# A change to a kernel

A Trainium2 kernel in raw Bass. Each change is traced through the code before it is run; then its result is given, and at the end why.

## The inputs

From the reference program:

~~~python
D_MODEL = 1024
BATCH = 1
SEQ = 256
DEPTH = 1
CHUNK = 64
Q_BLOCK = 2 * CHUNK
SB_HEADS = 8
SB_HEAD_DIM = 64
SB_WIDTH = SB_HEADS * SB_HEAD_DIM
SSM_GROUP = 16
SSM_WIDTH = 512
SSM_GROUPS = SSM_WIDTH // SSM_GROUP
SSM_STATE = 64
PLE_DIM = 256
N_EXPERTS = 32
TOP_K = 4
D_FF = D_MODEL
SWIGLU_LIMIT = 7.0
SWIGLU_ALPHA = 1.702
MOE_BLOCK = 256
EPS = 1e-6
IN_COLS = 3 * SB_WIDTH + SSM_WIDTH + 2 * D_MODEL
kernel_name = "hybrid_stickbreak_s5_moe_ple"
_drawn_inputs = setup_inputs
def setup_inputs(seed: int = 0) -> dict:
    key = jax.random.key(seed)
    ks = iter(jax.random.split(key, 40))
    f32 = jnp.float32
    L = DEPTH
    def nrm(shape, scale):
        return jax.random.normal(next(ks), shape, f32) * scale
    def gain(shape):
        return 1.0 + 0.05 * jax.random.normal(next(ks), shape, f32)
    n_idx = jnp.arange(SSM_STATE, dtype=f32)
    return {
        "x": nrm((BATCH, SEQ, D_MODEL), 1.0),
        "p": nrm((DEPTH, BATCH, SEQ, PLE_DIM), 1.0),
        "g_mix": gain((L, D_MODEL)),
        "w_in": nrm((L, D_MODEL, IN_COLS), D_MODEL ** -0.5),
        "g_q": gain((L, SB_HEAD_DIM)),
        "g_k": gain((L, SB_HEAD_DIM)),
        "w_attn_branch": nrm((L, SB_WIDTH, D_MODEL), SB_WIDTH ** -0.5),
        "a_re": -0.5 + nrm((L, SSM_GROUPS, SSM_STATE), 0.01),
        "a_im": math.pi * n_idx + nrm((L, SSM_GROUPS, SSM_STATE), 0.01),
        "log_dt": jax.random.uniform(next(ks), (L, SSM_GROUPS), f32,
                                     math.log(1e-3), math.log(1e-1)),
        "b_re": nrm((L, SSM_GROUPS, SSM_STATE, SSM_GROUP), (2 * SSM_GROUP) ** -0.5),
        "b_im": nrm((L, SSM_GROUPS, SSM_STATE, SSM_GROUP), (2 * SSM_GROUP) ** -0.5),
        "c_re": nrm((L, SSM_GROUPS, SSM_GROUP, SSM_STATE), (2 * SSM_STATE) ** -0.5),
        "c_im": nrm((L, SSM_GROUPS, SSM_GROUP, SSM_STATE), (2 * SSM_STATE) ** -0.5),
        "d_skip": gain((L, SSM_WIDTH)),
        "w_glu": nrm((L, SSM_WIDTH, 2 * D_MODEL), SSM_WIDTH ** -0.5),
        "b_glu": nrm((L, 2 * D_MODEL), 0.01),
        "w_out": nrm((L, D_MODEL, D_MODEL), D_MODEL ** -0.5),
        "g_ffn": gain((L, D_MODEL)),
        "w_router": nrm((L, D_MODEL, N_EXPERTS), D_MODEL ** -0.5),
        "b_router": nrm((L, N_EXPERTS), 0.01),
        "w_up": nrm((L, N_EXPERTS, D_MODEL, 2 * D_FF), D_MODEL ** -0.5),
        "b_up": nrm((L, N_EXPERTS, 2 * D_FF), 0.01),
        "w_down": nrm((L, N_EXPERTS, D_FF, D_MODEL), D_FF ** -0.5),
        "b_down": nrm((L, N_EXPERTS, D_MODEL), 0.01),
        "g_ple_gate": gain((L, D_MODEL)),
        "w_ple_gate": nrm((L, D_MODEL, D_MODEL), D_MODEL ** -0.5),
        "w_ple_proj": nrm((L, PLE_DIM, D_MODEL), PLE_DIM ** -0.5),
        "g_ple_post": gain((L, D_MODEL)),
    }
def setup_inputs(seed=0):
    import zlib
    import numpy as np
    out = dict(_drawn_inputs(seed))
    spreads = {}
    factors = {'g_q': 2.717,
     'g_k': 3.195,
     'a_re': 8.0,
     'b_re': 3.043,
     'b_im': 3.704,
     'b_glu': 5.382,
     'b_up': 8.0,
     'b_down': 8.0,
     'g_ple_gate': 6.874}
    for name, (base, spread) in spreads.items():
        noise = np.random.default_rng([zlib.crc32(name.encode()), seed]).standard_normal(out[name].shape)
        drawn = base * np.exp(spread * noise) if base else spread * noise
        out[name] = __import__('jax').numpy.asarray(drawn.astype(out[name].dtype))
    for name, factor in factors.items():
        out[name] = (out[name] * factor).astype(out[name].dtype)
    return out
~~~

## The kernel

This version passes the check below. Parts that the changes do not touch are left out, as marked.

~~~python
from contextlib import ExitStack
import concourse.bass as bass
from concourse import mybir
P = 128
HALF = P // 2
BANK = 512
NBANKS = 8
F32 = mybir.dt.float32
BF16 = mybir.dt.bfloat16
I32 = mybir.dt.int32
ALU = mybir.AluOpType
ACT = mybir.ActivationFunctionType
# ... lines 13 to 51 left out
def hybrid_layer(nc, x, p, g_mix, w_in, g_q, g_k, w_attn, a_re, a_im, log_dt, b_re, b_im, c_re, c_im, d_skip,
                 w_glu, b_glu, w_out, g_ffn, w_router, b_router, w_up, b_up, w_down, b_down,
                 g_ple_gate, w_ple_gate, w_ple_proj, g_ple_post, out):
    _, SEQ, D = x.shape
# ... lines 56 to 59 left out
    E = w_router.shape[2]
# ... lines 61 to 70 left out
    with ExitStack() as ctx:
        def sem(name):
            return ctx.enter_context(nc.semaphore(name))
        def sb(name, cols, dt=F32):
            return ctx.enter_context(nc.sbuf_tensor(name, [P, cols], dt))
        PLACES, PLACE = 9, 4096
# ... lines 77 to 88 left out
        bank = [ctx.enter_context(nc.psum_tensor(f"bank{i}", [P, BANK], F32)) for i in range(NBANKS)]
# ... lines 90 to 205 left out
        names = ("x_in_0 x_in_1 half_in gain_mix_in params_in later_in dt_in bc_in ident_set odd_set b_zero x_sq x_ms x_root x_normal dt_rows angle_set "
# ... lines 207 to 211 left out
                 "pt_full pt_set pp_full pp_set gt_full gt_set bias_full bias_add head_read early_half late_0 late_1 late_2 xt3_late xt3_again xt3_again_set gate_set gw_sum gm_sum gp_full gp_read pg_sum x3_set x3_sq x3_ms x3_root xt3_full xt3_set pg_full "
                 "pg_sig fin_set stored dve_step act_step pool_step").split()
        S = {n: sem(n) for n in names}
# ... lines 215 to 227 left out
        READ = {c: sem(f"read{c}") for c in (0, 1, 2, 4)} | {3: M["up_u"], 5: M["y_full"]}
# ... lines 229 to 252 left out
        OVER = [spot(E - 1, c) for c in range(PER_EXPERT)]
        GSIG = place(OVER[3])[:, 0:TB * D].rearrange("p (t d) -> p t d", t=TB)
# ... lines 255 to 257 left out
        KEPT = [place(OVER[2])[:, 512 * i:512 * (i + 1)] for i in range(4, 8)]
# ... lines 259 to 264 left out
        def expert_source(e, c, n=1):
            one = slice(e, e + 1) if isinstance(e, int) else bass.ds(e, 1)
# ... lines 267 to 285 left out
        def turn_tables(eng, st, lo, n, tmp_at):
            def tt(*a):
                return st.link(eng.tensor_tensor(*a))
            tiles = slice(lo, lo + n)
# ... lines 290 to 311 left out
        GX, UG, UU, WTB, ATB, YB = 0, 1, 2, 3, 4, 5
        SCATTER = (6, 7, WTB, ATB)
        SCATTER_LAST = (UU, WTB, ATB, YB)
        XT3B = (GX, 6, 7, UG)
        EMBED = (6, 7, YB, WTB)
        BIAS = (GX, ATB, 6, 7)
        PARTS = [(0, slice(0, 512), GX), (0, slice(512, D), 6), (1, slice(0, 512), 7), (1, slice(512, 768), UG),
                 (1, slice(768, D), UU)]
        FIRST_PARTS = [(0, slice(0, 512)), (0, slice(512, D)), (1, slice(512, D)), (1, slice(0, 256)), (1, slice(256, 512))]
# ... lines 321 to 331 left out
        def _(sp):
# ... lines 333 to 400 left out
            def load_piece(n, like, c):
                if isinstance(n, int) and (n, c) == (1, 3):
# ... lines 403 to 405 left out
                if isinstance(n, int) and (n, c) in HALVES:
                    for h, sem in enumerate((S[HALVES[n, c]], arrived[spot(n, c)])):
                        if h == 1 and n == 1:
                            left(n, c)
                        cols = slice(h * PLACE // 2, (h + 1) * PLACE // 2)
                        sp.dma_start(place(spot(n, c))[:, cols], expert_source(n, c)[:, cols]).then_inc(sem, 16)
# ... lines 412 to 442 left out
            def store(run):
                for i, (t, cols) in enumerate((FIRST_PARTS, [part[0:2] for part in PARTS])[run]):
                    sp.wait_ge(S["fin_set"], len(PARTS) * run + i + 1)
                    sp.dma_start(out[0, t * P:(t + 1) * P, cols], GSIG[:, t, cols]).then_inc(S["stored"], 16)
# ... lines 447 to 459 left out
        def _(pool):
# ... lines 461 to 495 left out
            for g in range(4):
                rows = slice(E * g, E * (g + 1))
# ... lines 498 to 519 left out
            for g in range(4):
                rows = slice(E * g, E * (g + 1))
# ... lines 522 to 536 left out
        def _(act):
# ... lines 538 to 621 left out
            for g in range(4):
                rows = slice(E * g, E * (g + 1))
# ... lines 624 to 628 left out
            def squared(t, cols, to):
                act.activation(JUNK[:, cols], X2[:, t, cols], ACT.Square,
# ... lines 631 to 638 left out
            def cast_first(i, h):
# ... lines 640 to 645 left out
                cols = slice(512 * h, 512 * (h + 1))
                act.activation(XB[0][:, i, cols], XN[:, 0, cols], ACT.Copy).then_inc(S["cast_first_set"], 1)
# ... lines 648 to 655 left out
            squared(0, slice(0, 512), 4)
            released(act, "outc")
            squared(0, slice(512, D), 2)
            normal(0)
            wait_full(act, "outc")
            cast_first(0, 0)
            cast_first(0, 1)
            act.wait_ge(S["prod_read"], 4)
            squared(1, slice(512, D), 3)
            cast_first(1, 0)
            released(act, "out3")
            squared(1, slice(0, 256), 6)
            cast_first(1, 1)
            cast_first(2, 0)
            cast_first(2, 1)
            released(act, "out4")
            squared(1, slice(256, 512), 7)
            normal(1)
            cast(0)
            act.wait_ge(S["top_set"], 1)
            for t in range(TB):
                act.activation(GATES[:, t, :], LOGIT[:, t, 0:E], ACT.Exp, bias=NTOP[:, t:t + 1]).then_inc(S["exp_set"], 1)
            cast(1)
            cast(2)
            def embeddings():
                act.wait_ge(S["pt_full"], 1)
                act.activation(PT_IN, pairs(bank[YB][:, :], PLE // P), ACT.Copy).then_inc(S["pt_set"], 1)
                act.wait_ge(S["gt_full"], 1)
                act.activation(GT, bank[ATB][:, 0:SEQ].rearrange("p (t n) -> p t n", t=TB),
                               ACT.Copy).then_inc(S["gt_set"], 1)
                for c in range(2):
                    act.wait_ge(S["pp_full"], TB * (c + 1))
                    for t in range(TB):
                        at = EMBED[TB * c + t]
                        act.activation(PLEV[:, t, 512 * c:512 * (c + 1)], bank[at][:, :], ACT.Copy)
                        act.activation(bank[at][:, :], bank[at][:, :], ACT.Square,
                                       accum_out=PSQ[:, TB * c + t:TB * c + t + 1]).then_inc(S["pp_set"], 1)
            def expert(m, n):
                act.wait_ge(m["g_set"], n + 1)
                act.activation(ACTS[:, 2, :], ACTS[:, 0, :], ACT.Sigmoid, scale=ALPHA).then_inc(m["sig_set"], 1)
                act.wait_ge(m["at_full"], n + 1)
                act.activation(ACTT, pairs(bank[ATB][:, :], WT), ACT.Copy).then_inc(m["at_set"], 1)
                act.wait_ge(m["y_full"], n + 1)
                act.activation(Y, bank[YB][:, :], ACT.Copy).then_inc(m["y_set"], 1)
            act.activation(TABLE, SSQ[:, 0:1], ACT.Sigmoid)
            with act.Fori(0, ASIDE) as e:
                expert(M, e)
            embeddings()
            expert(M, ASIDE)
            act.wait_ge(S["pp_ms"], 1)
            act.activation(PRT, PSQ[:, 0:TB], ACT.Sqrt).then_inc(S["pp_root"], 1)
            with act.Fori(ASIDE + 1, E) as e:
                expert(M, e)
            act.wait_ge(S["flag_set"], 1)
            crowd = act.value_load(flag[0:1, 0:1], min_val=0, max_val=SEQ)
            act.wait_ge(S["gate_gain_in"], 16)
            for i in (1, 3):
                act.wait_ge(S["xt3_full"], 3 + i // 2)
                for k in (2 * i, 2 * i + 1):
                    last = act.activation(XT3[:, k, :], bank[XT3B[i]][:, SEQ * (k % 2):SEQ * (k % 2 + 1)], ACT.Copy,
                                          scale=GPLE[:, k:k + 1])
                last.then_inc(S["xt3_late"], 1)
            def squares(run):
                for t in range(TB):
                    act.wait_ge(S["x3_set"], TB * run + t + 1)
                    act.activation(X3_SQ[:, t, :], X2[:, t, :], ACT.Square, accum_out=SSQ[:, 4 + t:5 + t]).then_inc(S["x3_sq"], 1)
                act.wait_ge(S["x3_ms"], 2 * run + 1)
                act.activation(RSTD[:, 4:6], SSQ[:, 4:6], ACT.Sqrt).then_inc(S["x3_root"], 1)
                act.wait_ge(S["x3_ms"], 2 * run + 2)
            def keep(i, full_by, at):
                act.wait_ge(S["gp_full"], full_by)
                act.activation(KEPT[i], bank[at][:, :], ACT.Copy).then_inc(S["gp_read"], 1)
            def gated(i):
                t, cols = FIRST_PARTS[i]
                act.wait_ge(S["pg_sum"], i + 1)
                act.activation(GSIG[:, t, cols], GSIG[:, t, cols], ACT.Sigmoid,
                               scale=RSTD[:, 4 + t:5 + t]).then_inc(S["pg_sig"], 1)
            squares(0)
            keep(0, 1, GX)
            gated(0)
# ... lines 736 to 744 stand in the diff
                        expert(M, E + e * PASSES + j)
                squares(1)
                for i, (t, cols, at) in enumerate(PARTS):
                    act.wait_ge(S["pg_full"], i + 1)
                    act.activation(GSIG[:, t, cols], bank[at][:, 0:cols.stop - cols.start], ACT.Sigmoid,
                                   scale=RSTD[:, 4 + t:5 + t]).then_inc(S["pg_sig"], 1)
        @block.vector
        def _(dve):
            st = Steps(dve, S["dve_step"])
            T = lambda i: S5[:, i, :]
            def ts(*a):
                return st.link(dve.tensor_scalar(*a))
            def tt(*a):
                return st.link(dve.tensor_tensor(*a))
            def stt(*a):
                return st.link(dve.scalar_tensor_tensor(*a))
            def mean_plus_eps(ap, n):
                return dve.tensor_scalar(ap, ap, 1.0 / n, EPS, ALU.mult, ALU.add)
            wait_full(dve, "gm")
            release(dve.tensor_copy(GMIX, ps("gm")[:, 0:DT]), "gm")
            dve.wait_ge(S["ident_set"], 1)
            for t in range(TB):
                dve.wait_ge(S["x_sq"], t + 1)
                mean_plus_eps(SSQ[:, t:t + 1], D).then_inc(S["x_ms"], 1)
                dve.wait_ge(S["x_root"], t + 1)
                st.link(dve.reciprocal(RSTD[:, t:t + 1], RSTD[:, t:t + 1]))
                dve.tensor_scalar(DIAG[:, t, :], ident[:, :], RSTD[:, t:t + 1], None, ALU.mult).then_inc(S["x_normal"], 1)
                if t == 0:
                    dve.wait_ge(S["dt_in"], 16)
                    dve.tensor_copy(PR[32:48, :].rearrange("p (q n) -> p q n", q=2),
                                    spread(LDT[32:48, :], N)).then_inc(S["dt_rows"], 1)
            released(dve, "gm")
            for t in range(TB):
                wait_full(dve, f"rs{t}")
                release(dve.tensor_copy(ROOTS[:, t, :], ps(f"rs{t}")[:, 0:P]), f"rs{t}")
                released(dve, f"rs{t}")
                for half in range(2):
                    job = f"ht{2 * t + half}"
                    wait_full(dve, job)
                    for k in range(4 * half, 4 * half + 4):
                        at = P * (k % 4)
                        last = dve.scalar_tensor_tensor(HT[:, k, t * P:(t + 1) * P], ps(job)[:, at:at + P], GMIX[:, k:k + 1],
                                                        ROOTS[:, t, :], ALU.mult, ALU.mult)
                    release(last, job)
            wait_full(dve, "par")
            release(dve.tensor_copy(PAR, ps("par")[:, 0:NPAR]), "par")
            released(dve, "par")
            def expm1(y, v, z):
                ts(z, v, 1.0 / 2 ** SQUARINGS, None, ALU.mult)
                ts(y, z, 1.0 / TAYLOR, 1.0, ALU.mult, ALU.add)
                for k in range(TAYLOR - 1, 1, -1):
                    stt(y, y, 1.0 / k, z, ALU.mult, ALU.mult)
                    ts(y, y, 1.0, None, ALU.add)
                tt(y, y, z, ALU.mult)
                for _ in range(SQUARINGS):
                    stt(y, y, 2.0, y, ALU.add, ALU.mult)
            LR, LI = PAR[:, P_ARE:P_ARE + TILES], PAR[:, P_AIM:P_AIM + TILES]
            expm1(T(0), PAR[:, P_LDT:P_LDT + TILES], T(1))
            ts(T(0), T(0), 1.0, None, ALU.add)
            tt(T(2), LR, T(0), ALU.mult)
            tt(T(3), LI, T(0), ALU.mult)
            expm1(T(4), T(2), T(1))
            ts(RHO, T(4), 1.0, None, ALU.add)
            ts(T(5), T(3), 1.0 / TWO_PI, None, ALU.mult)
            ts(T(5), T(5), ROUNDER, None, ALU.add)
            ts(T(5), T(5), -ROUNDER, None, ALU.add)
            stt(T(10), T(5), -TWO_PI_HI, T(3), ALU.mult, ALU.add)
            stt(T(10), T(5), -TWO_PI_MID, T(10), ALU.mult, ALU.add)
            stt(T(10), T(5), -TWO_PI_LO, T(10), ALU.mult, ALU.add)
            dve.tensor_scalar(T(10), T(10), PI_F32, -PI_F32, ALU.min, ALU.max).then_inc(S["angle_set"], 1)
            dve.wait_ge(S["sine_set"], 2)
            stt(T(14), T(13), -2.0, T(13), ALU.mult, ALU.mult)
            ts(AKC, T(14), 1.0, None, ALU.add)
            st.link(dve.tensor_copy(AKS, T(12)))
            dve.tensor_tensor(T(6), T(4), AKC, ALU.mult).then_inc(S["turn_set"], 1)
            dve.wait_ge(S["turn_set"], 1)
            tt(T(6), T(6), T(14), ALU.add)
            tt(T(7), RHO, T(12), ALU.mult)
# ... lines 823 to 952 left out
            def at(e):
                return slice(e, e + 1) if isinstance(e, int) else bass.ds(e, 1)
# ... lines 955 to 966 left out
            def add_output(job, t, cols):
                wait_full(dve, job)
                part = X2[:, t, cols]
                release(dve.tensor_tensor(part, part, ps(job)[:, 0:cols.stop - cols.start], ALU.add), job)
# ... lines 971 to 1024 left out
            add_output("out3", 1, slice(0, 256))
# ... lines 1026 to 1031 left out
            add_output("out4", 1, slice(256, 512))
# ... lines 1033 to 1043 left out
            dve.tensor_tensor(XS[:, 0:4, :], pairs(bank[GX][:, 0:4 * CAP], 4), spread(GFFN[:, 0:4], CAP),
# ... lines 1045 to 1055 left out
            def gathered(m, n):
                dve.wait_ge(m["gx_full"], n + 1)
                dve.tensor_tensor(XS, pairs(bank[GX][:, :], DT), spread(GFFN, CAP),
                                  ALU.mult).then_inc(m["xs_set"], 1)
            def activate(m, n):
                dve.wait_ge(m["up_g"], n + 1)
                dve.tensor_scalar(ACTS[:, 0, :], bank[UG][:, :], LIMIT, None, ALU.min).then_inc(m["g_set"], 1)
                dve.wait_ge(m["up_u"], n + 1)
                dve.tensor_scalar(ACTS[:, 1, :], bank[UU][:, :], LIMIT, -LIMIT, ALU.min, ALU.max).then_inc(m["dve_step"], 1)
                dve.wait_ge(m["dve_step"], n * 2 + 1)
                dve.scalar_tensor_tensor(ACTS[:, 1, :], ACTS[:, 1, :], 1.0, ACTS[:, 0, :], ALU.add,
                                         ALU.mult).then_inc(m["dve_step"], 1)
                dve.wait_ge(m["dve_step"], n * 2 + 2)
                dve.wait_ge(m["sig_set"], n + 1)
                dve.tensor_tensor(ACTS[:, 1, :], ACTS[:, 1, :], ACTS[:, 2, :], ALU.mult).then_inc(m["act_set"], 1)
            def weights_back(m, n):
                dve.wait_ge(m["wt_full"], n + 1)
                dve.tensor_copy(WSELT, bank[WTB][:, 0:SEQ].rearrange("p (t n) -> p t n", t=TB)).then_inc(m["wt_set"], 1)
            def turned_rows(banks):
                for i in banks:
                    last = dve.tensor_tensor(XT3[:, 2 * i:2 * i + 2, :], pairs(bank[XT3B[i]][:, :]),
                                             spread(GPLE[:, 2 * i:2 * i + 2], SEQ), ALU.mult)
                return last
            def add_up(m, n, last=False):
                for q in range(4):
                    t, c = divmod(q, 2)
                    dve.wait_ge(m["sc_full"], n * 4 + q + 1)
                    part = X2[:, t, 512 * c:512 * (c + 1)]
                    at = (SCATTER_LAST if last else SCATTER)[q]
                    dve.tensor_tensor(part, part, bank[at][:, :], ALU.add).then_inc(m["sc_add"], 1)
                    if last and c == 1:
                        dve.wait_ge(m["sc_add"], n * 4 + q + 1)
                        dve.memset(MARK, 0.0).then_inc(S["x3_set"], 1)
            def expert(m, n, last=False):
                if not last:
                    select(m, n + 1, SLOT[:, 0:CAP])
                select_weighted(m, n, SLOT[:, 0:CAP])
                activate(m, n)
                if not last:
                    gathered(m, n + 1)
                weights_back(m, n)
                if not last:
                    pick(m, n + 1)
                else:
                    dve.wait_ge(S["gate_gain_in"], 16)
                    for i in (0, 2):
                        dve.wait_ge(S["xt3_full"], 1 + i // 2)
                        turned_rows((i,)).then_inc(S["xt3_set"], 1)
                add_up(m, n, last)
            dve.wait_ge(S["exp_set"], TB)
            dve.wait_ge(S["chosen_set"], 2)
            tt(GATES, GATES, CHOSEN, ALU.mult)
            st.link(dve.tensor_reduce(SUM[:, 0:TB], GATES, AX, ALU.add))
            st.link(dve.reciprocal(SUM[:, 0:TB], SUM[:, 0:TB]))
            tt(GATES, GATES, spread(SUM[:, 0:TB], E), ALU.mult)
            dve.tensor_copy(GATES4.rearrange("p t (g e) -> p t g e", g=4),
                            GATES.unsqueeze(2).broadcast_to([P, TB, 4, E])).then_inc(S["gates_ready"], 1)
            rest(1)
            dve.wait_ge(S["cast_first_set"], 6)
            dve.wait_ge(S["cast_set"], 3)
            expert(M, 0)
            with dve.Fori(1, ASIDE) as e:
                expert(M, e)
            for q in range(4):
                t, c = divmod(q, 2)
                dve.wait_ge(S["bias_full"], q + 1)
                part = X2[:, t, 512 * c:512 * (c + 1)]
                dve.tensor_tensor(part, part, bank[BIAS[q]][:, :], ALU.add).then_inc(S["bias_add"], 1)
            expert(M, ASIDE)
            dve.wait_ge(S["pp_set"], 2 * TB)
            tt(PSQ[:, 0:TB], PSQ[:, 0:TB], PSQ[:, TB:2 * TB], ALU.add)
            mean_plus_eps(PSQ[:, 0:TB], D).then_inc(S["pp_ms"], 1)
            dve.wait_ge(S["pp_root"], 1)
            st.link(dve.reciprocal(PRT, PRT))
            dve.wait_ge(S["post_in"], 16)
            for t in range(TB):
                st.did(dve.scalar_tensor_tensor(PLEV[:, t, :], PLEV[:, t, :], PRT[:, t:t + 1], GPOST, ALU.mult, ALU.mult))
            st.settle()
            with dve.Fori(ASIDE + 1, E - 1) as e:
                expert(M, e)
            dve.wait_ge(S["flag_set"], 1)
            crowd = dve.value_load(flag[0:1, 0:1], min_val=0, max_val=SEQ)
            expert(M, E - 1, True)
            def mean_of_squares(run):
                dve.wait_ge(S["x3_sq"], TB * (run + 1))
                mean_plus_eps(SSQ[:, 4:6], D).then_inc(S["x3_ms"], 1)
# ... lines 1142 to 1152 stand in the diff
            dve.wait_ge(S["gm_sum"], 1)
            dve.tensor_tensor(GM_SUM[1], GM_SUM[0], gate_rows(0, 0), ALU.subtract).then_inc(S["gm_sum"], 1)
            mean_of_squares(0)
            dve.wait_ge(S["gm_sum"], 2)
            dve.tensor_tensor(GM_SUM[3], gate_rows(1, 0), GM_SUM[1], ALU.subtract).then_inc(S["gm_sum"], 1)
            dve.tensor_tensor(GM_SUM[2], gate_rows(0, 0), gate_rows(0, 1), ALU.subtract).then_inc(S["gm_sum"], 1)
            inverse_roots(0)
            dve.wait_ge(S["gp_read"], 1)
            dve.wait_ge(S["gp_full"], 2)
            dve.tensor_tensor(GSIG[:, 0, 0:512], bank[6][:, :], KEPT[0], ALU.add).then_inc(S["pg_sum"], 1)
            finish(0, *FIRST_PARTS[0])
            dve.wait_ge(S["gp_read"], 3)
# ... lines 1165 to 1178 stand in the diff
                    with dve.Fori(0, PASSES) as j:
                        n = E + e * PASSES + j
                        slots = SLOT[:, bass.ds(j * CAP + CAP, CAP)]
                        select(M, e, slots)
                        select_weighted(M, e, slots)
                        pick(M, e)
                        gathered(M, n)
                        activate(M, n)
                        weights_back(M, n)
                        add_up(M, n)
                dve.wait_ge(M["sc_add"], 4 * E * (PASSES + 1))
                for t in range(TB):
                    dve.memset(MARK, 0.0).then_inc(S["x3_set"], 1)
                    dve.wait_ge(S["x3_set"], TB + t + 1)
                dve.wait_ge(S["xt3_again"], 1)
                turned_rows(range(4)).then_inc(S["xt3_again_set"], 1)
                mean_of_squares(1)
                inverse_roots(1)
                for i, (t, cols, _) in enumerate(PARTS):
                    finish(len(PARTS) + i, t, cols)
        @block.tensor
        def _(pe):
            I = ident[:, :]
            def take(job):
                at, use = BANKS[job]
                if use:
                    pe.wait_ge(free[at], use)
                return bank[at]
            def done(ins, job):
                return ins.then_inc(full[BANKS[job][0]], 1)
            def arrive(key):
                at, use = TURN[key]
                pe.wait_ge(arrived[at], 16 * (use + 1))
            def raw(i):
                t, half = divmod(i, 2)
                b = take(f"ht{i}")
                pe.wait_ge(S[f"x_in_{t}"], 16)
                for k in range(4):
                    last = pe.transpose(b[:, P * k:P * (k + 1)], X[:, t, P * (4 * half + k):P * (4 * half + k + 1)], I)
                done(last, f"ht{i}")
            def roots(t):
                b = take(f"rs{t}")
                pe.wait_ge(S["x_normal"], t + 1)
                done(pe.matmul(b[:, 0:P], ONES, DIAG[:, t, :], start=True, stop=True), f"rs{t}")
            def parameters(job, rows, n):
                done(pe.transpose(take(job)[:, 0:n], rows[0:n, :], I[0:n, 0:n]), job)
            pe.wait_ge(S["ident_set"], 1)
            raw(0)
            raw(1)
            pe.wait_ge(S["gain_mix_in"], 16)
            parameters("gm", GM, DT)
            roots(0)
            raw(2)
            raw(3)
            roots(1)
            pe.wait_ge(S["params_in"], 16 * 2)
            pe.wait_ge(S["dt_rows"], 1)
            parameters("par", PR, NPAR)
            def columns(job, key, a, parts, rhs, n=DT, halves=(0, 1)):
                b = ps(job) if 0 not in halves else take(job)
                for i in halves:
                    m = parts[i]
                    for k in range(n):
                        last = pe.matmul(b[:, SEQ * i:SEQ * (i + 1)], weight(key, a)[:, k, P * m:P * (m + 1)], rhs[:, k, :],
                                         start=(k == 0), stop=(k == n - 1))
                if 1 in halves:
                    done(last, job)
            def tokens(name, t):
                n = "qkv".index(name)
                b = take(f"{name}{t}")
                for k in range(DT):
                    if n == 0 and k % 4 == 0:
                        released(pe, f"ht{2 * t + k // 4}")
                    if t == 0 and k == (DT // 2 if n == 0 else 0):
                        arrive(("in", n))
                    last = pe.matmul(b[:, :], HT[:, k, t * P:(t + 1) * P], weight(("in", n), DT)[:, k, :],
                                     start=(k == 0), stop=(k == DT - 1))
                done(last, f"{name}{t}")
            def projected(job, *halves):
# ... lines 1258 to 1289 left out
            def s5_in(blk):
                bs = [take(f"x{4 * blk + j}") for j in range(4)]
                for r in range(2):
                    for j in range(4):
                        rows = slice(32 * j, 32 * j + 32)
# ... lines 1295 to 1308 left out
            for s in range(PAIRS + 2):
                if s < PAIRS:
                    zs = [take(f"z{2 * s + q}") for q in range(2)]
                    for k, (lo, n) in enumerate(((0, SEQ), (P, P))):
                        for q in range(2):
                            rows = slice(DH * q, DH * (q + 1))
# ... lines 1315 to 1385 left out
            def product(job, of, w, ks=range(4), start=False, stop=True, cols=slice(0, 512)):
                b = ps(job)[:, 0:cols.stop - cols.start]
                for k in ks:
                    last = pe.matmul(b, of[:, k, :], w[:, k, cols], start=start and k == 0, stop=stop and k == 3,
# ... lines 1390 to 1407 left out
            def up_bias(m, n):
                pe.wait_ge(m["pick_set"], n + 1)
                for w in range(2):
                    for h in range(2):
                        rows = slice(E * (2 * w + h), E * (2 * w + h + 1))
                        pe.matmul(bank[UG + w][HALF * h:HALF * (h + 1), :], PICK[rows, :], BUP[rows, :], start=True, stop=False)
            def gather_first(t, ds):
                for d in ds:
                    to = bank[GX if d < 4 else YB][:, CAP * (d % 4):CAP * (d % 4 + 1)]
# ... lines 1417 to 1451 left out
            done(product("out3", quarter(1, 1), W_SUM[3], start=True, cols=slice(0, 256)), "out3")
# ... lines 1453 to 1459 left out
            product("out4", quarter(1, 1), W_SUM[3], ks=(0, 1), start=True, cols=slice(256, 512))
            released(pe, "out3")
            turn("xt3", 1, 0, 2)
            product("out4", quarter(1, 1), W_SUM[3], ks=(2,), cols=slice(256, 512))
# ... lines 1464 to 1467 left out
            done(product("out4", quarter(1, 1), W_SUM[3], ks=(3,), cols=slice(256, 512)), "out4")
# ... lines 1469 to 1474 left out
            vacant(GX)
# ... lines 1476 to 1480 left out
            vacant(UG, UU)
            pe.wait_ge(S["up_bias_set"], 4)
            up_bias(M, 0)
            pe.wait_ge(S["chosen_set"], 2)
            done(pe.matmul(b_rk[:, 0:E], tri_b[:, :], CHOSEN[:, 1, :], start=False, stop=True), "rk1")
            vacant(YB)
            gather_first(0, range(4, DT))
            pe.wait_ge(M["sel_set"], 1)
            pe.wait_ge(S["xn_set"], 2)
            gather_first(1, range(4)).then_inc(S["gx_half"], 1)
            pe.wait_ge(S["xn_half"], 2)
            gather_first(1, (4, 5))
            def head_count():
                vacant(7)
                for t in range(TB):
                    last = pe.matmul(bank[7][0:1, 2 * E:3 * E], ones_b[:, 0:1], CHOSEN[:, t, :], start=(t == 0), stop=(t == 1))
                last.then_inc(S["cnt_full"], 1)
            def gather(m, n):
                pe.wait_ge(m["sel_set"], n + 1)
                for d in range(DT):
                    for i in range(3 * TB):
                        part, t = divmod(i, TB)
                        last = pe.matmul(bank[GX][:, CAP * d:CAP * (d + 1)], XB[t][:, part, P * d:P * (d + 1)], SELB[:, t, :],
                                         start=(i == 0), stop=(i == 3 * TB - 1))
                last.then_inc(m["gx_full"], 1)
            def chunk(at, c):
                return place(at).rearrange("p (a n) -> p a n", a=2 if c < 4 else 4)
            def up(m, n, piece_in, beside=None, first=False):
                if first:
                    pe.wait_ge(S["xs_half"], 1)
                else:
                    pe.wait_ge(m["xs_set"], n + 1)
                for c in range(4):
                    if first and c == 2:
                        pe.wait_ge(m["xs_set"], n + 1)
                    halves = isinstance(n, int) and (n, c) in HALVES
                    if halves:
                        pe.wait_ge(S[HALVES[n, c]], 16)
                    piece = chunk(spot(n, c) if halves else piece_in(c), c)
                    for k in (2 * c, 2 * c + 1):
                        if halves and k == 2 * c + 1:
                            piece_in(c)
                        for w in range(2):
                            for h in range(2):
                                columns = piece[:, k % 2, F * w:F * (w + 1)].rearrange("p (m h j) -> p h m j", h=2, j=4)
                                last = pe.matmul(bank[UG + w][HALF * h:HALF * (h + 1), :].rearrange("p (m j) -> p m j", j=4),
                                                 XS[:, k, :], columns[:, h, :, :], start=False, stop=(k == DT - 1))
                            if k == DT - 1:
                                last.then_inc(m[("up_g", "up_u")[w]], 1)
                        if first and k == 0:
                            last.then_inc(S["head_read"], 1)
                    if c < 3:
                        last.then_inc(READ[c], 1)
                    if beside is not None:
                        beside(c)
            def turn_ahead(i, alone=False):
                for k in (2 * i, 2 * i + 1):
                    rows = X2[:, :, 512 * (k // 4):512 * (k // 4 + 1)].rearrange("p t (m k) -> p t k m", k=4)
                    for t in range(TB):
                        at = SEQ * (k % 2) + P * t
                        last = pe.matmul(bank[XT3B[i]][:, at:at + P], rows[:, t, k % 4, :], I,
                                         start=(k % 2 == 0 and t == 0), stop=alone, is_transpose=True, skip_group_check=True)
                return last
            def scatter_turned():
                for k in (0, 4, 1, 5, 2, 6, 3, 7):
                    rows = slice(HALF * (k // 4), HALF * (k // 4 + 1))
                    last = pe.matmul(bank[XT3B[k // 2]][:, SEQ * (k % 2):SEQ * (k % 2 + 1)],
                                     Y[rows, :].rearrange("p (m k) -> p k m", k=4)[:, k % 4, :],
                                     WSELT[rows, :, :].rearrange("p t n -> p (t n)"), start=False, stop=True,
                                     skip_group_check=True)
                    if k % 2:
                        last.then_inc(S["xt3_full"], 1)
            def down(m, n, piece_in, bias_of_next=True):
                pe.wait_ge(m["act_set"], n + 1)
                rows = ACTS[:, 1, :].rearrange("p (m j) -> p j m", j=4)
                for j in range(4):
                    last = pe.transpose(bank[ATB][:, P * j:P * (j + 1)], rows[:, j, :], I)
                last.then_inc(m["at_full"], 1)
                pe.wait_ge(m["wsel_set"], n + 1)
# ... lines 1560 to 1567 stand in the diff
                    if halves:
                        pe.wait_ge(S[HALVES[n, 4 + h]], 16)
                    piece = chunk(spot(n, 4 + h) if halves else piece_in(4 + h), 4 + h)
                    for j in range(4):
                        if halves and j == 2:
                            piece_in(4 + h)
                        for c in range(2):
                            last = pe.matmul(bank[YB][HALF * c:HALF * (c + 1), :], ACTT[:, j, HALF * h:HALF * (h + 1)],
                                             piece[:, j, 512 * c:512 * (c + 1)],
                                             start=(h == 0 and j == 0), stop=(h == 1 and j == 3))
# ... lines 1578 to 1583 stand in the diff
                    scatter_turned()
                for q in range(4):
                    t, c = divmod(q, 2)
                    rows = slice(HALF * c, HALF * (c + 1))
                    at = (SCATTER_LAST if isinstance(n, int) and n == E - 1 else SCATTER)[q]
                    pe.matmul(bank[at][:, :], WSELT[rows, t, :], Y[rows, :], start=True,
                              stop=True).then_inc(m["sc_full"], 1)
            def ring_piece(like, g=0):
                def arrive_at(c):
                    at = spot(like, c)
                    if (like, c) in LOAD:
                        pe.wait_ge(arrived[at], g * (16 * PER_PERIOD[at]) + 16 * LOAD[like, c])
                    return at
                return arrive_at
            def over_piece(passed):
                def arrive_at(c):
                    at = OVER[c]
                    pe.wait_ge(arrived[at], passed * 16 + 16 * (LOADS[at] + 1))
                    return at
                return arrive_at
            def embeddings():
                pe.wait_ge(M["sc_add"], 4 * ASIDE)
                pe.wait_ge(M["xs_set"], ASIDE + 1)
                pe.wait_ge(S["ple_in"], 32)
                for k in range(PLE // P):
                    for t in range(TB):
                        last = pe.transpose(bank[YB][:, SEQ * k + P * t:SEQ * k + P * (t + 1)], PIN[:, t, P * k:P * (k + 1)], I)
                last.then_inc(S["pt_full"], 1)
                pe.wait_ge(S["gates_ready"], 1)
                for t in range(TB):
                    last = pe.transpose(bank[ATB][:, P * t:P * (t + 1)], GATES4[:, t, :], I)
                last.then_inc(S["gt_full"], 1)
                pe.wait_ge(S["pt_set"], 1)
                for c in range(2):
                    for t in range(TB):
                        for k in range(PLE // P):
                            last = pe.matmul(bank[EMBED[TB * c + t]][:, :], PT_IN[:, k, P * t:P * (t + 1)],
                                             WPP[:, k, 512 * c:512 * (c + 1)], start=(k == 0), stop=(k == PLE // P - 1))
                        last.then_inc(S["pp_full"], 1)
                pe.wait_ge(S["down_bias_in"], 16 * 4)
                pe.wait_ge(S["gt_set"], 1)
                pe.wait_ge(S["pp_set"], 2)
                for q in range(4):
                    own = slice(E * q, E * (q + 1))
                    pe.matmul(bank[BIAS[q]][:, :], GT[own, q // 2, :], BDOWN[own, :], start=True,
                              stop=True).then_inc(S["bias_full"], 1)
            def rest_of_first(c):
                if c == 0:
                    gather_first(1, (6, 7)).then_inc(M["gx_full"], 1)
                    head_count()
            up(M, 0, ring_piece(0), beside=rest_of_first, first=True)
            pe.wait_ge(S["cast_set"], 3)
            gather(M, 1)
            vacant(WTB, ATB, YB, 6, 7)
            pe.wait_ge(S["flag_set"], 1)
            down(M, 0, ring_piece(0))
            for n in range(1, FIRST):
                up(M, n, ring_piece(n))
                gather(M, n + 1)
                down(M, n, ring_piece(n))
            with pe.Fori(0, (LAST - FIRST) // PERIOD) as g:
                with pe.If(g == (ASIDE - FIRST) // PERIOD):
                    embeddings()
                for j in range(FIRST, FIRST + PERIOD):
                    n = g * PERIOD + j
                    here = ring_piece(j, g)
                    up(M, n, here)
                    gather(M, n + 1)
                    down(M, n, here)
            for n in range(LAST, E - 1):
                up(M, n, ring_piece(n))
                gather(M, n + 1)
                down(M, n, ring_piece(n))
            crowd = pe.value_load(flag[0:1, 0:1], min_val=0, max_val=SEQ)
            up(M, E - 1, ring_piece(E - 1))
            pe.wait_ge(M["sc_add"], 4 * (E - 1))
            for i in range(3):
                turn_ahead(i)
            down(M, E - 1, ring_piece(E - 1), bias_of_next=False)
            def gate(part, ks):
                t, cols, at = PARTS[part]
                for k in ks:
                    last = pe.matmul(bank[at][:, 0:cols.stop - cols.start], XT3[:, k, P * t:P * (t + 1)],
                                     WPG[k // (DT // 2)][:, k % (DT // 2), cols],
# ... lines 1668 to 1676 left out
            def gate_product(at, of, w, ks=range(4), start=False, cols=slice(0, 512)):
                b = bank[at][:, 0:cols.stop - cols.start]
                for k in ks:
                    last = pe.matmul(b, of[:, k, :], w[:, k, cols], start=start and k == 0, stop=(k == 3), skip_group_check=True)
# ... lines 1681 to 1683 left out
            gate_product(GX, gate_rows(0, 0), gate_weights(0, 0), (0, 1), start=True)
            pe.wait_ge(S["xt3_late"], 1)
            gate_product(GX, gate_rows(0, 0), gate_weights(0, 0), (2, 3)).then_inc(S["gp_full"], 1)
# ... lines 1687 to 1689 left out
            gate_product(6, gate_rows(1, 0), gate_weights(1, 0), start=True).then_inc(S["gp_full"], 1)
            pe.wait_ge(S["gm_sum"], 1)
            pe.wait_ge(S["gw_sum"], 1)
            gate_product(7, GM_SUM[0], GW_SUM[0], start=True).then_inc(S["gp_full"], 1)
# ... lines 1694 to 1696 left out
            gate_product(GX, GM_SUM[1], GW_SUM[1]).then_inc(S["gp_full"], 1)
            pe.wait_ge(S["gp_read"], 2)
            pe.wait_ge(S["gm_sum"], 3)
            gate_product(7, GM_SUM[3], gate_weights(1, 1)).then_inc(S["gp_full"], 1)
# ... lines 1701 to 1703 left out
            gate_product(GX, GM_SUM[2], GW_SUM[2]).then_inc(S["gp_full"], 1)
            pe.wait_ge(S["gw_sum"], 4)
            for h in range(2):
                gate_product((UG, UU)[h], gate_rows(1, 1), GW_SUM[3], start=True,
                             cols=slice(256 * h, 256 * (h + 1))).then_inc(S["gp_full"], 1)
            with pe.If(crowd > CAP):
# ... lines 1710 to 1719 left out
                for i in range(4):
                    last = turn_ahead(i, True)
# ... lines 1722 to 1746 left out
~~~

## The check

Each version is built for the chip and then run in the instruction-level simulator with its race detector on. The run must end, and the outputs must be finite and agree with the reference within bounds. A version can fail by a data race, a semaphore race, a deadlock, NaN or inf, wrong values, a read of memory that it has not written, or a refusal by the build. The simulator fills memory that was never written with NaN and refuses most reads of bytes that still belong to an earlier tile.

## Change 1, to the kernel above

~~~diff
--- before.py
+++ after.py
@@ -736,9 +736,10 @@
             keep(1, 3, 7)
             keep(2, 4, GX)
             gated(1)
+            gated(2)
             keep(3, 6, GX)
-            for i in (2, 3, 4):
-                gated(i)
+            gated(3)
+            gated(4)
             with act.If(crowd > CAP):
                 with act.Fori(0, E) as e:
                     with act.Fori(0, PASSES) as j:
@@ -1142,11 +1143,19 @@
             def inverse_roots(run):
                 dve.wait_ge(S["x3_root"], run + 1)
                 dve.reciprocal(RSTD[:, 4:6], RSTD[:, 4:6]).then_inc(S["x3_ms"], 1)
-            def finish(i, t, cols):
+            def scaled(i, t, cols):
                 dve.wait_ge(S["pg_sig"], i + 1)
                 dve.tensor_tensor(GSIG[:, t, cols], GSIG[:, t, cols], PLEV[:, t, cols], ALU.mult).then_inc(S["gate_set"], 1)
+            def added(i, t, cols):
                 dve.wait_ge(S["gate_set"], i + 1)
                 dve.tensor_tensor(GSIG[:, t, cols], GSIG[:, t, cols], X2[:, t, cols], ALU.add).then_inc(S["fin_set"], 1)
+            def finish(i, t, cols):
+                scaled(i, t, cols)
+                added(i, t, cols)
+            def last_sum(h):
+                cols = slice(256 * h, 256 * (h + 1))
+                dve.wait_ge(S["gp_full"], 7 + h)
+                dve.tensor_tensor(GSIG[:, 1, cols], bank[(UG, UU)[h]][:, 0:256], KEPT[3][:, cols], ALU.add).then_inc(S["pg_sum"], 1)
             dve.wait_ge(S["xt3_late"], 2)
             dve.wait_ge(S["xt3_set"], 2)
             dve.tensor_tensor(GM_SUM[0], gate_rows(0, 1), gate_rows(1, 1), ALU.add).then_inc(S["gm_sum"], 1)
@@ -1165,14 +1174,16 @@
             dve.wait_ge(S["gp_full"], 5)
             dve.tensor_tensor(GSIG[:, 0, 512:], bank[7][:, :], KEPT[2], ALU.add).then_inc(S["pg_sum"], 1)
             finish(1, *FIRST_PARTS[1])
+            dve.wait_ge(S["gp_full"], 6)
+            dve.tensor_tensor(GSIG[:, 1, 512:], bank[GX][:, :], KEPT[1], ALU.add).then_inc(S["pg_sum"], 1)
+            scaled(2, *FIRST_PARTS[2])
             dve.wait_ge(S["gp_read"], 4)
-            dve.tensor_tensor(GSIG[:, 1, 512:], KEPT[1], KEPT[3], ALU.add).then_inc(S["pg_sum"], 1)
-            finish(2, *FIRST_PARTS[2])
-            for h in range(2):
-                cols = slice(256 * h, 256 * (h + 1))
-                dve.wait_ge(S["gp_full"], 7 + h)
-                dve.tensor_tensor(GSIG[:, 1, cols], bank[(UG, UU)[h]][:, 0:256], KEPT[3][:, cols], ALU.add).then_inc(S["pg_sum"], 1)
-                finish(3 + h, *FIRST_PARTS[3 + h])
+            last_sum(0)
+            added(2, *FIRST_PARTS[2])
+            scaled(3, *FIRST_PARTS[3])
+            last_sum(1)
+            added(3, *FIRST_PARTS[3])
+            finish(4, *FIRST_PARTS[4])
             with dve.If(crowd > CAP):
                 dve.wait_ge(S["gp_full"], 8)
                 with dve.Fori(0, E) as e:
@@ -1560,8 +1571,6 @@
                 for t in range(TB):
                     last = pe.transpose(bank[WTB][:, P * t:P * (t + 1)], WSEL[:, t, :], I)
                 last.then_inc(m["wt_full"], 1)
-                if isinstance(n, int) and n == E - 1:
-                    turn_ahead(3)
                 pe.wait_ge(m["at_set"], n + 1)
                 for h in range(2):
                     halves = isinstance(n, int) and (n, 4 + h) in HALVES
@@ -1578,6 +1587,8 @@
                     last.then_inc(READ[4 + h], 1)
                 if bias_of_next:
                     up_bias(m, n + 1)
+                if isinstance(n, int) and n == E - 1:
+                    turn_ahead(3)
                 pe.wait_ge(m["wt_set"], n + 1)
                 pe.wait_ge(m["y_set"], n + 1)
                 if isinstance(n, int) and n == E - 1:
~~~

### Trace

1. Hunks in order.
- ACT tail: `gated(2)` moves ahead of `keep(3, 6, GX)`, and `gated(3)`, `gated(4)` are written out. Touches bank GX (0), KEPT[3], GSIG, `pg_sum`, `pg_sig`, `gp_read`.
- DVE definitions: `finish` is split into `scaled` (`pg_sig`, `gate_set`) and `added` (`gate_set`, `fin_set`). `last_sum(h)` reads UG/UU and KEPT[3].
- DVE tail: part 2's sum now reads bank[GX] after `gp_full` 6 instead of KEPT[3] after `gp_read` 4. The sums, scales and adds of parts 2, 3 and 4 are interleaved.
- PE `down`: `turn_ahead(3)` for n = E-1 leaves the place before the `at_set` wait.
- PE `down`: it returns after the down matmuls, before the `wt_set` and `y_set` waits. Touches bank UG (XT3B[3]) and X2.

2. Which product does `gp_full` 6 stand for? The PE increments, in order, are GX (1), 6 (2), 7 (3), GX with GM_SUM[1] (4), 7 with GM_SUM[3] (5), GX with GM_SUM[2] (6), UG (7), UU (8). Only the tensor engine increments it, and matmuls complete in program order, so a value of 6 means that GX is final. After it the printed code writes only UG and UU until the `crowd` branch. KEPT[3] was a plain Copy of GX after that same value, so `bank[GX] + KEPT[1]` has the same operands as `KEPT[1] + KEPT[3]`.

3. Is KEPT[1] there? `keep(1, 3, 7)` is ACT's second `gp_read` increment. The DVE has passed `dve.wait_ge(S["gp_read"], 3)` before part 1's sum. Three increments from one strict FIFO engine cover the second. KEPT[1] is ready.

4. Can ACT and DVE touch bank GX together? They would both read it, and the Trainium skill's PSUM page counts two readers of one bank and quadrant as a collision. DVE reads GX and increments `pg_sum` to 3 on completion. ACT's `gated(2)` waits `pg_sum >= 3`, and `keep(3, 6, GX)` follows it on ACT, so the DVE read is finished first. From the other side, ACT's earlier GX read, `keep(2, 4, GX)`, gives `gp_read` 3, which DVE already holds. Neither direction overlaps.

5. Could PE overwrite GX under the new DVE reader? The next writer is inside the `crowd` branch, whose first waits (1710-1719) are left out. The old reader of that final GX was `keep(3)`. The DVE read now precedes `keep(3)` through `pg_sum` 3, so any wait that covers `keep(3)`, whether `gp_read` 4 or something later, covers the DVE read too. For the product at value 6 itself the write precedes the read by `gp_full`. The waits before it, at 1701-1703, are not printed and are not changed.

6. Does a cycle arise? Values by hand:
- DVE: sum 2 (needs `gp_full` 6) gives `pg_sum` 3. `scaled(2)` needs `pg_sig` 3.
- ACT: `gated(2)` needs `pg_sum` 3 and gives `pg_sig` 3. Then `keep(3)` needs `gp_full` 6 and gives `gp_read` 4. Then `gated(3)` needs `pg_sum` 4.
- DVE: `scaled(2)` gives `gate_set` 3. The wait for `gp_read` 4 is met. `last_sum(0)` needs `gp_full` 7 and gives `pg_sum` 4. `added(2)` needs `gate_set` 3 and gives `fin_set` 3. `scaled(3)` needs `pg_sig` 4, which `gated(3)` supplies, and gives `gate_set` 4.
- DVE: `last_sum(1)` needs `gp_full` 8 and gives `pg_sum` 5. `added(3)` needs `gate_set` 4 and gives `fin_set` 4. `finish(4)` needs `pg_sig` 5, gives `gate_set` 5, then `fin_set` 5.
PE would have to depend on `pg_sum` or `gp_read` 4 before its product 6, 7 or 8 to close a loop. The printed waits there are `gp_read` 2, `gm_sum` 3 and `gw_sum` 4. GX's product 6 must come after `keep(2)`, which is `gp_read` 3, and ACT issues that before anything moved. Every count is reached.

7. Do the stores still match? `store(0)` waits `fin_set` i+1 and stores FIRST_PARTS[i]. `added` runs in the order 2, 3, 4, after 0 and 1. Part 2 is (1, 512:D), part 3 is (1, 0:256), part 4 is (1, 256:512). `last_sum(0)` writes (1, 0:256) and `last_sum(1)` writes (1, 256:512), in agreement with parts 3 and 4. The writes of `last_sum(0)` are disjoint from part 2, and those of `last_sum(1)` from part 3 under ACT or DVE, so no half-finished part is overwritten.

8. Same-engine read-after-write on DVE: `scaled(i)` writes what `added(i)` reads, and the DRAIN is no fence. `dve.wait_ge(S["gate_set"], i + 1)` stands in `added` each time, and `gate_set` rises one per part in the same order. `scaled` reads ACT's output after `pg_sig` i+1. In the second run, `finish(5 + i)` needs `pg_sig` and `gate_set` of 6 + i, and totals after the first run are 5 and 5, as before.

9. Operand legality: `dve.tensor_tensor(GSIG..., bank[GX][:, :], KEPT[1], ALU.add)` takes one PSUM input, one SBUF input, 512 fp32 columns each. That satisfies the limit of one PSUM tensor input per DVE instruction.

10. KEPT's bytes may be reloaded in the `crowd` branch (OVER[2]); those SP waits are left out. KEPT[1]'s last read is still at `pg_sum` 3 and KEPT[3]'s last at `pg_sum` 5, so no read moved to a later count of `pg_sum` or `fin_set`.

11. `turn_ahead(3)`: is UG free at the new place? DVE reads UG in `activate`, and `down` opens with `pe.wait_ge(m["act_set"], n + 1)`, later in DVE's chain than that read. UG's matmul group ended with `stop=(k == DT - 1)`. The down matmuls in between write YB only and `up_bias` is off by `bias_of_next=False`. Nothing else writes UG before `scatter_turned`.

12. Does the transpose still precede its accumulation? The k = 6, t = 0 transpose has start=True, clears UG's bits, and the fp32 transposes set them over 4 × 128 columns. `scatter_turned`, printed after it with `start=False`, then adds in k = 6, 7. PE program order keeps that order.

13. Is X2 still the value from before expert 31? `pe.wait_ge(M["sc_add"], 4 * (E - 1))` = 124 precedes it. DVE's `add_up` for the last expert waits `sc_full` n·4 + 1, which the scatter matmuls after `turn_ahead(3)` post. The transposes' reads of X2 therefore end before the first new X2 write. The `bias_add` writes lie earlier on DVE's queue than expert ASIDE.

14. Bank sharing during the moved transposes: ACT reads YB and DVE may read WTB (`weights_back`), while PE writes UG. The banks are 5, 3 and 1, so nothing collides. `last` is not used between `turn_ahead(3)` and its next assignment, and `READ[4 + h]` was posted earlier.

15. Weighing: the riskiest new access is DVE's read of bank GX beside ACT's `keep(3, 6, GX)`, closed by `act.wait_ge(S["pg_sum"], i + 1)` in `gated(2)` ahead of that copy. The moved transposes are closed by the `act_set` wait and PE order. Remaining doubt sits only in unprinted waits of the `crowd` branch. The forecast is that the version passes.

Verdict before the run: it passes the check (chance of passing: 94 in 100).

### Result

The version passed the check. It also gave the right result on a Trainium2 chip.

## Why change 1 passed

A near version failed with a data race:

~~~text
PsumBankConflict: PSUM bank conflict (core 0): Activation READ(bank0) and the earlier DVE READ(bank0) both use PSUM bank 0, partitions 0-31, and nothing orders them: the earlier instruction is DVE instruction #844 and engine Activation is only synchronized with DVE instructions through #841.
Prior Instruction I-1969 : DVE TensorTensor wait:S[gp_full]>=6 out=[dt.float32@ring_set+1536:[[36864, 128], [1, 512]]] in=[dt.float32@bank0_set:[[512, 128], [1, 512]], dt.float32@ring_set+35328:[[36864, 128], [1, 512]]] op=AluOpType.add  update:S[pg_sum]++1
[cut]
~~~

From that version to this one:

~~~diff
--- before.py
+++ after.py
@@ -737,7 +737,8 @@
             keep(2, 4, GX)
             gated(1)
+            gated(2)
             keep(3, 6, GX)
-            for i in (2, 3, 4):
-                gated(i)
+            gated(3)
+            gated(4)
             with act.If(crowd > CAP):
                 with act.Fori(0, E) as e:
~~~

The easiest place to break is PSUM bank 0. The change makes the DVE sum of part 2 read `bank[GX]` directly after `gp_full` 6. ACT's `keep(3, 6, GX)` waits for that same count and also reads the bank, so `gp_full` alone releases both readers at once. The PSUM skill page counts two engines reading one bank and quadrant together as a collision.

The line that prevents it is `gated(2)`, placed before `keep(3, 6, GX)`. It runs `act.wait_ge(S["pg_sum"], i + 1)` with i = 2. The third `pg_sum` increment is attached to that very DVE read, so ACT reaches its copy only after the read has completed.

The near version has `keep(3, 6, GX)` before the loop over 2, 3, 4. ACT's last `pg_sum` wait there is the 2 in `gated(1)`, met by the sum of part 1. The message fits: ACT is synchronized with DVE only through #841, and the unordered read is #844. The DVE code issues sum 1, then the scale and the add of `finish(1, ...)`, then sum 2, which is three instructions further on. I-1969 waits `S[gp_full]>=6` and updates `S[pg_sum]++1`, as the code does.

The trace in hindsight. The forecast was right. Step 4 decided it: it found the two readers of GX and closed them with `pg_sum` 3 in `gated(2)`, which is the edge that the near version lacks. The counts agree on a recount: eight `gp_full` increments, `pg_sum` 3 for the sum of part 2, and `sc_add` 124 as 4 × 31.

Step 5 and part of step 6 rested on left-out lines: the waits before the sixth gate product and those that open the `crowd` branch. Step 10 left the SP waits open as well. The passing run settles the waits before the sixth product for the simulator. The printed text does not show whether the run took the `crowd` branch, so that part stays open.

To carry over. When an engine starts to read a PSUM bank directly and another engine already reads that bank on the same producer count, look for a wait that orders the two reads. The producer's semaphore orders each of them only after the write.
